# A change to a kernel

A Trainium2 kernel in raw Bass. Each change is traced through the code before it is run; then its result is given, and at the end why.

## The inputs

From the reference program:

~~~python
D_MODEL = 1024
BATCH = 1
SEQ = 512
DEPTH = 2
HEAD_DIM = 64
QBLOCK = 128
N_A = 8
N_B = 8
N_B_KV = 2
WINDOW = 128
N_C = 8
N_IDX = 8
D_IDX = 32
TOPK_MAX = 256
N_D = 8
Q_LORA = 256
KV_LORA = 128
QK_NOPE = 64
QK_ROPE = 32
V_DIM = 64
ROPE_THETA = 10000.0
REL_BUCKETS = 32
REL_MAX_EXACT = 16
REL_MAX_DIST = 128
REL_SLOTS = N_B + N_C
D_FF = 4 * D_MODEL
EPS = 1e-6
EVEN_SIZES = (N_A * HEAD_DIM, N_A * HEAD_DIM, N_A * HEAD_DIM, N_A,
              N_B * HEAD_DIM, N_B_KV * HEAD_DIM, N_B_KV * HEAD_DIM)
EVEN_IN = sum(EVEN_SIZES)
EVEN_OUT = N_A * HEAD_DIM + N_B * HEAD_DIM
ODD_SIZES = (N_C * HEAD_DIM, HEAD_DIM, HEAD_DIM,
             N_IDX * D_IDX, D_IDX, N_IDX,
             Q_LORA, KV_LORA, QK_ROPE)
ODD_IN = sum(ODD_SIZES)
ODD_OUT = N_C * HEAD_DIM + N_D * V_DIM
kernel_name = "hybrid_fox_swa_dsa_mla_trunk"
_drawn_inputs = setup_inputs
def setup_inputs(seed: int = 0) -> dict:
    key = jax.random.key(seed)
    ks = jax.random.split(key, 20)
    NE = (DEPTH + 1) // 2
    NO = DEPTH // 2
    f32 = jnp.float32
    def nrm(k, shape, fan_in):
        return jax.random.normal(k, shape, f32) * (fan_in ** -0.5)
    def gain(k, shape):
        return 1.0 + 0.02 * jax.random.normal(k, shape, f32)
    return {
        "x": jax.random.normal(ks[0], (BATCH, SEQ, D_MODEL), f32),
        "norm_mix_e": gain(ks[1], (NE, D_MODEL)),
        "w_in_e": nrm(ks[2], (NE, D_MODEL, EVEN_IN), D_MODEL),
        "b_forget": 2.0 + 0.5 * jax.random.normal(ks[3], (NE, N_A), f32),
        "sink_logits": 0.5 * jax.random.normal(ks[4], (NE, N_B), f32),
        "w_out_e": nrm(ks[5], (NE, EVEN_OUT, D_MODEL), EVEN_OUT),
        "norm_mix_o": gain(ks[6], (NO, D_MODEL)),
        "w_in_o": nrm(ks[7], (NO, D_MODEL, ODD_IN), D_MODEL),
        "norm_cq": gain(ks[8], (NO, Q_LORA)),
        "norm_ckv": gain(ks[9], (NO, KV_LORA)),
        "w_uq": nrm(ks[10], (NO, Q_LORA, N_D * (QK_NOPE + QK_ROPE)), Q_LORA),
        "w_ukv": nrm(ks[11], (NO, KV_LORA, N_D * (QK_NOPE + V_DIM)), KV_LORA),
        "w_out_o": nrm(ks[12], (NO, ODD_OUT, D_MODEL), ODD_OUT),
        "norm_mlp": gain(ks[13], (DEPTH, D_MODEL)),
        "w_mlp1": nrm(ks[14], (DEPTH, D_MODEL, D_FF), D_MODEL),
        "w_mlp2": nrm(ks[15], (DEPTH, D_FF, D_MODEL), D_FF),
        "rel_bias": 0.5 * jax.random.normal(ks[16], (REL_BUCKETS, REL_SLOTS), f32),
        "norm_final": gain(ks[17], (D_MODEL,)),
    }
def setup_inputs(seed=0):
    import zlib
    import numpy as np
    out = dict(_drawn_inputs(seed))
    spreads = {}
    factors = {'norm_mix_e': 4.436,
     'sink_logits': 8.0,
     'norm_mix_o': 5.97,
     'norm_cq': 8.0,
     'norm_ckv': 8.0,
     'norm_final': 2.868}
    for name, (base, spread) in spreads.items():
        noise = np.random.default_rng([zlib.crc32(name.encode()), seed]).standard_normal(out[name].shape)
        drawn = base * np.exp(spread * noise) if base else spread * noise
        out[name] = __import__('jax').numpy.asarray(drawn.astype(out[name].dtype))
    for name, factor in factors.items():
        out[name] = (out[name] * factor).astype(out[name].dtype)
    return out
~~~

## The kernel

This version passes the check below. Parts that the changes do not touch are left out, as marked.

~~~python
from contextlib import ExitStack
import numpy as np
import concourse.bass as bass
from concourse import mybir
F32 = mybir.dt.float32
F32R = mybir.dt.float32r
BF16 = mybir.dt.bfloat16
ALU = mybir.AluOpType
ACT = mybir.ActivationFunctionType
AX = mybir.AxisListType
P = 128
D = 1024
KT = D // P
S = 512
# ... lines 15 to 113 left out
PRODUCTS = ((A11, "z", True, 0, "x", (0, 0)), (S1, "v", True, 1, "x", (1, 1)), (S2, "z", False, 2, "x", (0, 1)),
# ... lines 115 to 120 left out
def trunk(nc, x, norm_mix_e, w_in_e, b_forget, sink_logits, w_out_e, norm_mix_o, w_in_o, norm_cq, norm_ckv,
          w_uq, w_ukv, w_out_o, norm_mlp, w_mlp1, w_mlp2, rel_bias, norm_final,
          c_onehot, c_fixed, c_rope, out):
    with ExitStack() as ctx:
# ... lines 125 to 128 left out
        bank = [ctx.enter_context(nc.psum_tensor(f"bank{i}", [P, 512], F32)) for i in range(8)]
# ... lines 130 to 132 left out
        ones = sb("ones", [P, P])
# ... lines 134 to 244 left out
        x_turned = sem("x_turned")
        x_copied_a = sem("x_copied_a")
        x_copied_v = sem("x_copied_v")
# ... lines 248 to 414 left out
        def pt_bank_of(j, i):
            banks = [b for _, b, _, _, _ in pt_parts(j)]
# ... lines 417 to 501 left out
        def _(sp):
# ... lines 503 to 551 left out
                    if g + 1 < FAST:
                        load_first_quarters(layer, g + 1)
                        sp.wait_ge(quarter_lo, HALVES * (G + 1))
                        load_quarter(layer, g + 1, "z", 1, 1)
                load_first(layer, n0, FAST, range(2, KT))
                if layer == 0:
                    sp.wait_ge(combo_lo, PARTS * FAST)
                    sp.wait_ge(quarters_made, 8 * FAST)
                    sp.dma_start(uq_raw, w_uq[0].rearrange("(k p) n -> p k n", p=P)).then_inc(low_loaded, 16)
                    sp.dma_start(ukv_raw, w_ukv[0]).then_inc(low_loaded, 16)
                w2 = w_mlp2[layer].rearrange("(g k p) n -> g p k n", p=P, k=KT)
                for m in range(KT):
                    n = n0 + KT * (FAST + 1) + m
                    sp.wait_ge(w_hi, n - 1)
                    sp.wait_ge(w_lo, n - 1)
                    dst = raw[:, n % 2, :].rearrange("p (k n) -> p k n", k=KT)
                    sp.dma_start(dst, w2[FAST, :, :, P * m:P * (m + 1)]).then_inc(raw_loaded[n % 2], 16)
            def load_strip(j):
                slot, h = j % 2, j % NH
                if attention(j - 2) in "BC":
                    sp.wait_ge(max_ready, banks_before(j - 1))
                rows, width = (skew_b, 2 * W) if attention(j) == "B" else (skew_c, S)
                pitch = rows.shape[2]
                src = rows[h, 0:1, P - 1:P]
                src = bass.AP(src.tensor, src.offset, [[pitch - 1, P], [1, width]])
                sp.dma_start(strip_raw[:, slot, 0:width], src).then_inc(strip_loaded[slot], 16)
            def spread_bias(i):
                h = i % NH
                rows, off, width = (skew_b, C_LEN, B_LEN) if i < NH else (skew_c, 0, C_LEN)
                row = NH * (i // NH) + h
                sp.dma_start(rows[h, :, 0:width], bias_rows[row:row + 1, off:off + width].to_broadcast([P, width]))\
                    .then_inc(bias_spread, 16)
            for a in range(NQ):
                if a == 2:
                    load_slab(0)
                sp.dma_start(x_rows[a], x[0, P * a:P * (a + 1), :]).then_inc(x_loaded[a], 16)
            for dst, src in ((rstd_k[:, P:2 * P], c_fixed[:, P + N_GATE:2 * P + N_GATE]), (table[0:BUCKETS, :], rel_bias),
                             (onehot, c_onehot), (rope[:, :], c_rope),
                             (sink_in[:, :], sink_logits.to_broadcast([P, NH]))):
                sp.dma_start(dst, src).then_inc(setup_loaded, 16)
            for r in range(0, HD, NH):
                sp.dma_start(bfor[r:r + NH, :], b_forget.rearrange("a h -> h a")).then_inc(setup_loaded, 16)
            for n in range(2, LEAD + 3):
                load_slab(n)
            sp.wait_ge(bias_copied, 1)
            sp.dma_start(bias_rows, bias_out).then_inc(bias_stored, 16)
            for s in FIRST_STEPS:
                for n in SLABS_AT.get(s, ()):
                    load_slab(n + 3)
                if s == 10:
                    load_slab(W_SPARE_B)
                if s == -1:
                    sp.wait_ge(bias_stored, 16)
                for i in SPREAD_AT.get(s, ()):
                    spread_bias(i)
                if NH <= s + 4 < 2 * NH:
                    if s + 4 == NH:
                        sp.wait_ge(bias_spread, 16 * NH)
                        sp.wait_ge(fg_in, 3)
                    load_strip(s + 4)
            load_slab(N_OUT0 + 4)
            for n in range(N_OUT0 + 5, N_MLP0):
                load_slab(n)
            sp.wait_ge(pt_ready, pt_before(2 * NH))
            load_mlp(0, N_MLP0, "mlp0")
            for n in range(N_IN1, N_OUT1 + 4):
                load_slab(n)
            sp.wait_ge(late_lo, 8)
            sp.wait_ge(bias_spread, 16 * 2 * NH)
            for j in range(3 * NH, 4 * NH):
                load_strip(j)
            for n in range(N_OUT1 + 4, N_MLP1):
                load_slab(n)
            sp.wait_ge(pt_ready, pt_before(4 * NH))
            load_mlp(1, N_MLP1, "mlp1")
            for a in range(NQ):
                sp.wait_ge(fin_v, a + 1)
                sp.wait_ge(fin_a, a + 1)
                sp.dma_start(out[0, P * a:P * (a + 1), :], otok[a]).then_inc(out_stored, 16)
            sp.wait_ge(out_stored, 16 * NQ)
# ... lines 632 to 637 stand in the diff
                return mm(dst, lhs[1], rhs[0], start=False, stop=stop, skip_group_check=not check)
            def slab(n, slot, dst, acts, tile_wait=None, width=P, norm_part=None, after=KT - 1, hooks={}):
                pe.wait_ge(w_hi, n + 1)
                pe.wait_ge(w_lo, n + 1)
                for k in range(KT):
                    if tile_wait:
                        tile_wait(k)
                    cols = slice(width * k, width * (k + 1))
                    last = product(dst, (wh[:, slot, cols], wl[:, slot, cols]), (acts[0][:, k, :], acts[1][:, k, :]),
                                   start=k == 0, stop=k == KT - 1)
                    if k == KT - 1:
                        last.then_inc(slab_done, 1)
                    if norm_part and k == after:
                        norm_part()
                    if k in hooks:
                        hooks[k]()
            def slab_tiles(n, ks, whole, act=lambda a, k: (xh, xl)[a][:, k, :]):
                pe.wait_ge(w_hi, n + 1)
                pe.wait_ge(w_lo, n + 1)
                for k in ks:
                    cols = slice(P * k, P * (k + 1))
                    w = weights(n)
                    last = product(pj(n)[:, :], (w[0][:, cols], w[1][:, cols]), (act(0, k), act(1, k)),
                                   start=k == whole[0], stop=k == whole[-1])
                if ks[-1] == whole[-1]:
                    last.then_inc(slab_done, 1)
            def sum_squares(norm):
                if norm in ("cq", "ckv"):
                    pe.wait_ge(sq_ready, SQ_BEFORE[norm] + NORM_TILES[NORMS.index(norm)])
                else:
                    pe.wait_ge(sq_added, ADD_BEFORE[norm] + NORM_TILES[NORMS.index(norm)] - 1)
                second = sq[:, 1, :] if norm == "cq" else None
                for a in range(NQ):
                    last = mm(bank[0][:, a:a + 1], sqsum[:, P * a:P * (a + 1)], ones[:, 0:1], start=True, stop=second is None)
                    if second is not None:
                        last = mm(bank[0][:, a:a + 1], second[:, P * a:P * (a + 1)], ones[:, 0:1], start=False, stop=True)
                last.then_inc(sum_ready, 1)
            def spread(norm):
                pe.wait_ge(diag_ready, NORMS.index(norm) + 1)
                mm(bank[0][:, :], ones[:, :], sq[:, 0, :], start=True, stop=True).then_inc(spread_done, 1)
            def turn_values(n, b):
                pe.wait_ge(slab_taken, n + 1)
                for a in range(NQ):
                    last = nc.tensor.transpose(bank[b][:, P * a:P * (a + 1)], tbuf[:, n % 2, P * a:P * (a + 1)],
                                               ident[:, :])
                last.then_inc(vt_ready, 1)
            def turn_output(a, half):
                for k in range(4):
                    last = nc.tensor.transpose(out_rows(a, half)[:, P * k:P * (k + 1)],
                                               xT[:, 4 * half + k, P * a:P * (a + 1)], ident[:, :])
                last.then_inc(fin_turned[half], 1)
            def first_slabs(n0, norm, g):
                for s in range(KT):
                    n = KT * g + (n0 + s)
                    pe.wait_ge(slab_taken, n - 3)
                    wait = (lambda k: pe.wait_ge(xg_lo, XG_BEFORE[norm] + k + 1)) if s == 0 else None
                    part = {0: lambda: sum_squares(norm), 1: lambda: spread(norm)}.get(s) if isinstance(g, int) and g == 0 else None
                    slab(n, (n0 + s) % 2, pj(n0 + s)[:, :], xn, wait, norm_part=part, after=6 - 2 * s)
            def fast_group(layer, n0, norm, g):
                G0 = FAST * layer
                first_slabs(n0, norm, g)
                for i, (c, pair, fresh, slot, _, _) in enumerate(PRODUCTS):
                    pe.wait_ge(quarter_lo, HALVES * g + (HALVES * G0 + 2 * i + 2))
                    if i < 3 or i == 5:
                        pe.wait_ge(combo_lo, PARTS * g + (PARTS * G0 + {0: 13, 1: 14, 2: 15, 5: 16}[i]))
                    w = quarter_w[slot]
                    for b in range(2):
                        if i >= 2:
                            pe.wait_ge(product_taken, BANKS_DONE * g + (BANKS_DONE * G0 + 2 * (i - 2) + b + 1))
                        for d in range(2):
                            dst = bank[{"z": 2, "v": 0}[pair] + b][:, HS * d:HS * (d + 1)]
                            c0 = P * (2 * b + d)
                            for j in range(4):
                                cols = slice(HD2 * (j % 2) + c0, HD2 * (j % 2) + c0 + P)
                                last = product(dst, (w[0][j // 2][:, cols], w[1][j // 2][:, cols]),
                                               (combo_h[:, c, j, :], combo_l[:, c, j, :]), start=fresh and d == j == 0,
                                               stop=j == 3, check=False)
                        last.then_inc(product_done, 1)
            def plain_group(layer, n0, norm):
                first_slabs(n0, norm, FAST)
# ... lines 718 to 727 left out
            def scores(j):
# ... lines 729 to 747 left out
                for i, (blk, b, col, width, _) in enumerate(units(j)):
# ... lines 749 to 753 left out
                    if kind == "B":
# ... lines 755 to 760 left out
                        mm(dst, qh, kb[0][:, kv, ks], start=True, stop=False)
                        last = mm(dst, qh, kb[1][:, kv, ks], start=False, stop=True)
                    else:
                        dst = bank[b][:, col:col + width]
                        if kind == "A":
                            own, e = pairs[(h // 2) % 2], h % 2
                            mm(dst, own["q"][:, e, qs], own["k1"][:, e, 0:width], start=True, stop=False)
                            mm(dst, own["q2"][:, e, qs], own["k2"][:, e, 0:width], start=False, stop=False)
                            last = mm(dst[:, P * blk:P * (blk + 1)], ident_b[:, :], causal[:, :], start=False, stop=True)
                        elif kind == "D":
                            product(dst, (qd[0][:, slot, qs], qd[1][:, slot, qs]),
                                    (kd[0][:, slot, 0:width], kd[1][:, slot, 0:width]), start=True, stop=False)
                            last = mm(dst[:, P * blk:P * (blk + 1)], ident_b[:, :], causal[:, :], start=False, stop=True)
                        else:
                            t = h // 2
                            q = (xh, xl)[h % 2][:, t, qs]
                            mm(dst, q, kc[0][:, 0:width], start=True, stop=False)
                            last = mm(dst, q, kc[1][:, 0:width], start=False, stop=not blk)
                            if blk:
                                c0, w = SC[blk]
                                last = mm(dst, ident_b[:, :], mask_c[:, c0:c0 + w], start=False, stop=True)
# ... lines 782 to 789 left out
            def turn_probs(j, parts_of=lambda kind: range(4)):
# ... lines 791 to 801 left out
                for i in parts_of(attention(j)):
# ... lines 803 to 805 left out
                    for q in range(q0, q0 + nq, P):
                        blk = q // P
                        _, _, _, width, pcol = unit_of(j, blk)
# ... lines 809 to 813 left out
                        if j >= 2 * NH:
                            done = mm(dst, probs[:, slot, c:c + P], diag[slot][:, q:q + P], start=True, stop=True)
# ... lines 816 to 819 left out
            def values_of(j, dst, stationary, check=True):
                for i, (kt, b, col, q0, nq) in enumerate(pt_parts(j)):
# ... lines 822 to 824 left out
                    mm(out_q, stationary(kt), probT_h[:, pc:pc + nq], start=i == 0, stop=False, skip_group_check=not check)
                    last = mm(out_q, stationary(kt), probT_l[:, pc:pc + nq], start=False, stop=i == 3,
# ... lines 827 to 871 left out
            def latent_keys(t):
                if t == 0:
                    pe.wait_ge(norm_ready, NORMS.index("ckv") + 1)
                else:
                    pe.wait_ge(dq_taken, 2 * t + 1)
                product(key_bank(t)[:, :], (wuk[0][:, P * t:P * (t + 1)], wuk[1][:, P * t:P * (t + 1)]),
                        ckv).then_inc(dk_ready, 1)
            def heads(first, last, steps):
                for s in steps:
                    if first <= s + 2 < last:
                        scores(s + 2)
                    if latent(first, s + 4):
                        latent_query((s + 4) % NH)
                    if first <= s:
                        values(s)
                    if first <= s + 1 < last:
                        turn_probs(s + 1)
                    if latent(first, s + 4) and s % 2 == 0:
                        latent_keys((s + 4) % NH // 2)
            def first_slab(n, norm_part=None, after=KT - 1):
                if n >= 4:
                    pe.wait_ge(slab_taken, n - 1 if n >= 6 else n - 3)
                if n >= 6 and is_v(n - 2):
                    pe.wait_ge(p_lo, placed(n - 2))
                rows = HD if n == FA else P
                slab(n, n % 2, pj(n)[0:rows, :], (xh, xl), (lambda k: pe.wait_ge(xg_lo, k + 1)) if n == 0 else None,
                     width=rows, norm_part=norm_part, after=after)
            def turn_own(n):
                pe.wait_ge(slab_taken, n + 1)
                for a in range(NQ):
                    last = nc.tensor.transpose(pj(n)[:, P * a:P * (a + 1)], tbuf[:, n % 2, P * a:P * (a + 1)], ident[:, :])
                last.then_inc(vt_ready, 1)
            def first_out_tiles(i, k0, k1):
                if i < 2:
                    pe.wait_ge(slab_taken, N_OUT0 - 1 + i)
                else:
                    pe.wait_ge(exp_done, banks_before(NH if i == 2 else 2 * NH))
                if k1 < KT:
                    pe.wait_ge(att_lo, k1)
                else:
                    pe.wait_ge(att_last_lo, 1)
                slab_tiles(N_OUT0 + i, range(k0, k1), range(KT), att)
            def first_parts(kind):
                return range(3 if kind == "A" else 4)
            def last_part(kind):
                return [3]
            def first_step(s):
                if s + 2 < 2 * NH:
                    scores(s + 2)
                if 0 <= s < NH:
                    turn_probs(s, last_part)
                ns = slabs_of(s)
                for n in slabs_of(s - 1):
                    if is_v(n) and n not in V_INSIDE:
                        turn_own(n)
                for n in ns:
                    if n - 1 in V_INSIDE:
                        first_slab(n, lambda: turn_own(n - 1), 2)
                    else:
                        first_slab(n)
                for part in OUT_TILES_AT.get(s, ()):
                    first_out_tiles(*part)
                if 0 <= s:
                    first_values(s)
                if s == 2 * NH - 1:
                    for part in LAST_OUT_TILES:
                        first_out_tiles(*part)
                if 0 <= s + 1 < 2 * NH:
                    turn_probs(s + 1, first_parts)
            def out_projection(n0, last):
                order = OUT_ORDER1
                pe.wait_ge(o_pair_lo, NH - 1)
                slab_tiles(n0, order[:-1], order)
                values(last - 1)
                slab_tiles(n0 + 1, order[:-1], order)
                pe.wait_ge(o_pair_lo, NH)
                slab_tiles(n0, order[-1:], order)
                slab_tiles(n0 + 1, order[-1:], order)
                for n in range(n0 + 2, n0 + KT):
                    if n >= n0 + 4:
# ... lines 952 to 957 stand in the diff
                for half in range(2):
                    for k in range(4):
                        last = nc.tensor.transpose(bank[2 * a + half][:, P * k:P * (k + 1)],
                                                   x_tok[a][half][:, P * k:P * (k + 1)], ident[:, :])
                    last.then_inc(x_turned, 1)
                if a == 2:
                    pe.wait_ge(gains_loaded, 16 * 7)
                    pe.wait_ge(x_copied_v, 1)
                    nc.tensor.transpose(bank[0][:, 0:N_GAIN], g_rows, ident[0:N_GAIN, 0:N_GAIN]).then_inc(gains_turned, 1)
            def bias_products():
                pe.wait_ge(setup_loaded, 16 * N_SETUP)
                for c in range(2):
# ... lines 970 to 975 stand in the diff
            first_slab(3)
            bias_products()
            first_slab(4, lambda: turn_own(3), 4)
            for s in FIRST_STEPS:
                first_step(s)
            for i in range(3):
                first_out_tiles(i, KT - 1, KT)
            first_out_tiles(3, 3, KT)
            for n in range(N_OUT0 + 4, N_OUT0 + KT):
                pe.wait_ge(slab_taken, n - 3)
                if n == N_OUT0 + 7:
                    pe.wait_ge(o_sum, 2 * NH)
                slab_tiles(n, range(KT), range(KT), att)
            mlp(0, N_MLP0, "mlp0")
            def input_slab(i, hooks={}):
                n = N_IN1 + i
                pe.wait_ge(slab_taken, n - 1 if i == 6 else n - 3)
                slab(n, n % 2, pj(n)[:, :], (xh, xl), (lambda k: pe.wait_ge(xg_lo, 2 * KT + k + 1)) if i == 0 else None,
                     hooks=hooks)
            input_slab(0, {6: lambda: sum_squares("mix_o")})
            input_slab(1, {4: lambda: spread("mix_o")})
            input_slab(2)
            pe.wait_ge(slab_taken, N_IN1 + 2)
            slab_tiles(N_IN1 + 3, range(2), range(KT))
            pe.wait_ge(wi_scaled, 1)
            for a in range(NQ):
                last = nc.tensor.transpose(bank[7][:, 8 * a:8 * a + 8], w_scaled[:, P * a:P * (a + 1)],
                                           ident[0:8, 0:8])
            last.then_inc(wi_turned, 1)
            for n, (g, blk) in enumerate(IDX_GROUPS):
                if n == 0:
                    pe.wait_ge(ki_lo, 1)
                    pe.wait_ge(ki_spread, 1)
                if n == 1:
                    pe.wait_ge(widx_ready, 1)
                    pe.wait_ge(idx_added, 2)
                if n >= 2:
                    pe.wait_ge(idx_added, 4 * n - 2)
                if blk == 1:
                    pe.wait_ge(qi_lo, g + 1)
                w = SC[blk][1]
                qs = slice(P * blk, P * (blk + 1))
                for a, b in ((0, 0), (0, 1), (1, 0)):
                    for i in range(4):
                        rows = slice(32 * i, 32 * (i + 1))
                        last = mm(idx_bank(4 * n + i)[:, 0:w], qi[a][rows, g, qs], ki[b][rows, 0:w], start=(a, b) == (0, 0), stop=a == 1)
                        if a == 1:
                            last.then_inc(idx_ready, 1)
                for m, k in IDX_TILES[n]:
                    if k == 0:
                        pe.wait_ge(slab_taken, N_IN1 + m - 1)
                    slab_tiles(N_IN1 + m, [k], range(KT))
            slab_tiles(N_IN1 + 5, range(2, KT), range(KT))
            def latent_values(a):
                if a == 0:
                    pe.wait_ge(p_lo, SPLIT0 + 3)
                    pe.wait_ge(low_lo, N_LOW)
                if a >= 2:
                    pe.wait_ge(dv_lo, a - 1)
                ts = slice(P * a, P * (a + 1))
                product(bank[1 + a % 2][:, :], (ckv[0][:, ts], ckv[1][:, ts]), wuv).then_inc(dv_ready, 1)
            pe.wait_ge(idx_added, 4 * len(IDX_GROUPS))
            def cq_read():
                pe.wait_ge(norm_ready, NORMS.index("cq") + 1)
                sum_squares("ckv")
            def first_latents():
                heads(2 * NH, 4 * NH, steps1[:1])
            input_slab(6, {2: lambda: sum_squares("cq")})
            input_slab(7, {1: lambda: spread("cq"), 6: cq_read})
            pe.wait_ge(widx_ready, 1)
            turn_values(N_IN1 + 6, 3)
            input_slab(8, {4: lambda: spread("ckv"), 7: first_latents})
            latent_values(0)
            latent_values(1)
            input_slab(9, {4: lambda: heads(2 * NH, 4 * NH, steps1[1:2])})
            latent_values(2)
            latent_values(3)
            input_slab(10, {1: lambda: heads(2 * NH, 4 * NH, steps1[2:3])})
            heads(2 * NH, 4 * NH, steps1[3:-1])
            out_projection(N_OUT1, 32)
# ... lines 1056 to 1068 left out
        def _(act):
# ... lines 1070 to 1177 left out
            def quarter_rounded(G, i, halves=range(2)):
                _, _, _, slot, name, _ = PRODUCTS[i]
# ... lines 1180 to 1254 left out
            def load_exp():
                nc.scalar.activation(spare[:, :], ones[:, 0:1], ACT.Exp)
# ... lines 1257 to 1386 left out
            nc.scalar.activation(spare[:, :], ones[:, 0:1], ACT.Sqrt)
# ... lines 1388 to 1397 left out
            for m in range(KT):
                if m in (0, 4):
                    act.wait_ge(x_copied_v, 2 * NQ - 1 + m // 4)
# ... lines 1401 to 1414 left out
            nc.scalar.activation(spare[:, :], ones[:, 0:1], ACT.Ln)
# ... lines 1416 to 1501 left out
        def _(pool):
# ... lines 1503 to 1547 left out
            def pair_lo(s):
                tile, _ = out_tile(s)
# ... lines 1550 to 1581 left out
            def output_lo(j):
                tile, _ = out_tile(j)
# ... lines 1584 to 1648 left out
        def _(dve):
# ... lines 1650 to 1777 left out
            def quarter_low(G, i, half):
                _, _, _, slot, name, _ = PRODUCTS[i]
# ... lines 1780 to 1791 left out
            def product_added(G, i):
                _, pair, _, _, _, (tokens, cols) = PRODUCTS[i]
# ... lines 1794 to 1804 left out
            def fast_group(layer, n0, g):
# ... lines 1806 to 1811 left out
                for s in range(KT):
# ... lines 1813 to 1847 left out
                    else:
                        dve.wait_ge(sums_made, SUMS * G + 4 * j + 4)
                        for k, (c0, c1, src, _) in enumerate(second_combos(j)):
# ... lines 1851 to 1914 left out
            def maxima(j):
# ... lines 1916 to 1923 left out
                for i, (blk, b, col, w, _) in enumerate(us):
# ... lines 1925 to 1944 left out
            def normalise(j):
                sums(j)
                dve.wait_ge(rsum_ready, j + 1)
                for blk, _, _, w, pc in units(j):
# ... lines 1949 to 1957 left out
            def outputs_summed(s):
                _, r = out_tile(s)
# ... lines 1960 to 1962 left out
            def last_output_lo():
                j = 2 * NH - 1
                tile, _ = out_tile(j)
# ... lines 1966 to 2043 left out
            v.memset(ones[:, :], 1.0).then_inc(memsets_done, 1)
            for half, a in ((0, 0), (1, 0), (0, 1), (1, 1), (0, 2), (1, 2), (0, 3), (1, 3)):
                dve.wait_ge(x_turned, 2 * a + half + 1)
                v.tensor_copy(xT[:, 4 * half:4 * half + 4, P * a:P * (a + 1)],
                              bank[2 * a + half][:, :].rearrange("p (k c) -> p k c", k=4)).then_inc(x_copied_v, 1)
            dve.wait_ge(x_copied_v, 2 * NQ)
# ... lines 2050 to 2166 left out
~~~

## The check

Each version is built for the chip and then run in the instruction-level simulator with its race detector on. The run must end, and the outputs must be finite and agree with the reference within bounds. A version can fail by a data race, a semaphore race, a deadlock, NaN or inf, wrong values, a read of memory that it has not written, or a refusal by the build. The simulator fills memory that was never written with NaN and refuses most reads of bytes that still belong to an earlier tile.

## Change 1, to the kernel above

~~~diff
--- before.py
+++ after.py
@@ -632,6 +632,9 @@
         @block.tensor
         def _(pe):
             mm = nc.tensor.matmul
+            def keep_busy(b, count):
+                for _ in range(count):
+                    mm(bank[b][:, 0:P], ones[:, :], ones[:, :], start=True, stop=True)
             def product(dst, lhs, rhs, start=True, stop=True, check=True):
                 mm(dst, lhs[0], rhs[0], start=start, stop=False, skip_group_check=not check)
                 mm(dst, lhs[0], rhs[1], start=False, stop=False, skip_group_check=not check)
@@ -952,6 +955,8 @@
                         pe.wait_ge(slab_taken, n - 3)
                     slab_tiles(n, order, order)
             steps1 = head_steps(2 * NH, 4 * NH)
+            pe.wait_ge(memsets_done, 1)
+            keep_busy(7, 14)
             pe.wait_ge(fixed_loaded, 16)
             for a in range(NQ):
                 pe.wait_ge(x_loaded[a], 16)
@@ -970,6 +975,8 @@
                     last = mm(bank[1 + c][0:2 * NH, :], table, onehot[:, 512 * c:512 * (c + 1)], start=True, stop=True)
                 last.then_inc(bias_made, 1)
             pe.wait_ge(memsets_done, 1)
+            pe.wait_ge(x_copied_v, 2)
+            keep_busy(1, 16)
             first_slab(0)
             first_slab(1, lambda: spread("mix_e"), 0)
             first_slab(2)
~~~

### Trace

1. The hunks, in order.
 - Hunk 1 adds a helper `keep_busy(b, count)`. It issues `count` matmuls into `bank[b][:, 0:P]`, both operands `ones[:, :]`, with start and stop true.
 - Hunk 2 adds `pe.wait_ge(memsets_done, 1)` and `keep_busy(7, 14)` before `fixed_loaded` and the x transposes. It touches bank 7, `ones` and `memsets_done`.
 - Hunk 3 adds `pe.wait_ge(x_copied_v, 2)` and `keep_busy(1, 16)` before `first_slab(0)`. It touches bank 1, `ones` and `x_copied_v`.

2. Operand legality. `ones = sb("ones", [P, P])` is the 128 x 128 stationary operand that `spread` also passes to `mm`. As moving operand it has 128 columns, under the 512 limit. The output is 128 x 128 fp32, 512 bytes per partition inside one 2 KiB bank. `bank` is F32 and the Trainium skill gives fp32 as TensorE's PSUM output on trn2. The name `mm` is bound one line above the helper, and the loop variable `_` is local to it. No allocation grows.

3. Who writes `ones` before the first read? The DVE issues `v.memset(ones[:, :], 1.0).then_inc(memsets_done, 1)`, and hunk 2 waits for 1 before its first matmul. The increment rides on the memset itself, so it marks completion. Could another memset meet this wait? The printed code has one increment of `memsets_done`, and the older wait for `ones` uses the same value; further increments, if any, would be in left-out lines. The printed pair orders the bytes.

4. Does the earlier wait close a cycle? On DVE, the printed memset precedes `dve.wait_ge(x_turned, 2 * a + half + 1)`, so it does not sit behind the transposes that PE now delays. The lines just before the memset are left out. Nothing printed makes the memset depend on PE. The loads of `x_rows[a]` on SP wait for nothing from these PE instructions in the printed loop.

5. Bank 7, the 14 matmuls. Trips 0, 7 and 13 all write columns 0 to 127 of bank 7 with start true, so each overwrites. The next writer of bank 7 is the transpose for a = 3, half = 1: `bank[2 * a + half]` is bank 7, columns 0:512 over k = 0..3. The Trainium skill states that TensorE matmuls start and complete in program order, and a transpose is a matmul in transpose mode, so the dummy values are replaced before `x_turned` reaches 8. The DVE reads bank 7 only after `x_turned` 8, which is its eighth copy. No reader sees ones-products, and no engine is shown reading bank 7 earlier.

6. Bank 1, the 16 matmuls. It holds the transpose of a = 0, half = 1. Its reader is the second entry of the DVE loop, `(1, 0)`: wait `x_turned` 2, copy `bank[1]`, increment `x_copied_v` to 2. Can the wait pass before that copy ends? The loop order gives value 1 for bank 0 and 2 for bank 1; both increments come from DVE, a strict FIFO engine, on the copy instructions. The wait for 2 therefore covers exactly the reader of bank 1. The last total is 8, which matches `dve.wait_ge(x_copied_v, 2 * NQ)`. Copies 3 to 8 may still run, but they read banks 2 to 7: other banks, so no collision.

7. Could this wait hang? All eight transposed banks are issued on PE before it, so `x_turned` reaches 8 and DVE can make copy 2. The gains transpose at a = 2 already waits for `x_copied_v` 1. The wait closes.

8. Is the bias result in bank 1 damaged? `bias_products` is only defined above hunk 3; its call comes after `first_slab(3)`. It writes `bank[1 + c][0:2 * NH, :]`, rows 0 to 15 of banks 1 and 2, with start true, after the dummy matmuls on the same queue. The set bits in bank 1 do no harm: start clears the quadrant's bits over the whole bank and overwrites. The bias reader waits on `bias_made`, so it comes later.

9. Other uses of bank 1 at that time. `spread("mix_e")` and the gains use bank 0. `pj` is left out; if `pj(0..3)` named bank 1, those writes would follow in PE order and start with `start=k == 0`. A left-out ACT access to bank 1 in the startup phase is not visible. Printed lines give DVE all eight copies, and ACT waits for `x_copied_v` 7 and 8 in its loop over m, at m = 0 and m = 4.

10. Accumulation groups. Every x transpose and dummy matmul is complete in itself, so no open group in bank 1 or 7 is cut.

11. Weighing. Nothing found fails. The riskiest access is `keep_busy(1, 16)` over a bank DVE was reading, closed by `pe.wait_ge(x_copied_v, 2)` against the loop order `(0, 0), (1, 0)`. The residual doubt is left-out startup lines on ACT or DVE. The forecast is a pass.

Verdict before the run: it passes the check (chance of passing: 90 in 100).

### Result

The version passed the check. It also gave the right result on a Trainium2 chip.

## Why change 1 passed

A near version failed with a data race:

~~~text
PsumBankConflict: PSUM bank conflict (core 0): PE WRITE(bank4) and the earlier DVE READ(bank4) both use PSUM bank 4, partitions 0-31, and nothing orders them: the earlier instruction is DVE instruction #7 and engine PE is only synchronized with DVE instructions through #3.
Prior Instruction I-9535 : DVE TensorCopy wait:S[x_turned]>=5 out=[dt.float32@xT_set+256:[[4096, 128], [512, 4], [1, 128]]] in=[dt.float32@bank4_set:[[512, 128], [1, 512]]]  update:S[x_copied_v]++1
[cut]
~~~

From that version to this one:

~~~diff
--- before.py
+++ after.py
@@ -976,5 +976,6 @@
                 last.then_inc(bias_made, 1)
             pe.wait_ge(memsets_done, 1)
-            keep_busy(4, 16)
+            pe.wait_ge(x_copied_v, 2)
+            keep_busy(1, 16)
             first_slab(0)
             first_slab(1, lambda: spread("mix_e"), 0)
~~~

The riskiest access is `keep_busy(1, 16)`. Its 16 matmuls overwrite columns 0 to 127 of `bank[1]`, which held the transpose for a = 0, half = 1 until DVE copied it out.

The DVE loop copies in the order `(0, 0), (1, 0)`, and each copy carries `.then_inc(x_copied_v, 1)`. Value 2 therefore means that the copy out of `bank[1]` has completed. The new `pe.wait_ge(x_copied_v, 2)` is exactly that order.

The near version had `keep_busy(4, 16)` without this wait. Its message names the DVE copy that waits for `x_turned` >= 5, the fifth copy, out of `bank[4]`, as instruction #7, and says PE is synchronized only through #3. Counting back from #7, #3 is the first copy, which matches the `pe.wait_ge(x_copied_v, 1)` before the gains transpose. Copy 5 was not covered.

The deciding rule is in the message, and the PSUM page states it too: two engines on one bank and quadrant must be ordered. Moving to bank 1 and waiting for 2 covers the copy concerned.

In `keep_busy(7, 14)` the dummy writes precede the transposes into `bank[7]` on the same in-order engine, and `memsets_done` covers `ones`.

The trace in hindsight. The forecast was right. Step 6 decided it: it matched the wait value 2 to the second DVE copy, the one that reads `bank[1]`, and noted that the later copies use banks 2 to 7. Step 3 (further increments of `memsets_done`), step 4 (lines before the memset), step 8 (the bias reader) and step 9 (`pj`, ACT in the startup phase) rested on left-out lines. The pass settles that none of these raised a fault in the simulator, and the chip run also gave the right result.

To carry over. When filler matmuls are put into a PSUM bank that another engine has been draining, find that bank's copy in the reader's loop order and check that the wait value on its semaphore reaches that copy.
